# A change to a kernel

A Trainium2 kernel in raw Bass. Each change is traced through the code before it is run; then its result is given, and at the end why.

## The inputs

From the reference program:

~~~python
D_MODEL = 1024
BATCH = 1
SEQ = 256
DEPTH = 2
HEAD_DIM = 64
ATTN_HEADS = 8
ATTN_WIDTH = ATTN_HEADS * HEAD_DIM
GLA_HEADS = 4
GLA_DK = 64
GLA_DV = 128
GLA_K_WIDTH = GLA_HEADS * GLA_DK
GLA_V_WIDTH = GLA_HEADS * GLA_DV
GLA_GATE_RANK = 16
GLA_TAU = 16.0
GLA_CHUNK = 64
MIX_WIDTH = ATTN_WIDTH + GLA_V_WIDTH
IN_WIDTH = 3 * ATTN_WIDTH + 2 * GLA_K_WIDTH + 2 * GLA_V_WIDTH + GLA_GATE_RANK
D_FF = -(-8 * D_MODEL // (3 * 256)) * 256
ROPE_THETA = 500000.0
ROPE_DIM = HEAD_DIM // 4
DILATED_PATTERNS = ((128, 1), (512, 4), (2048, 16))
N_PATTERNS = len(DILATED_PATTERNS)
N_KEYS = DILATED_PATTERNS[0][0] // DILATED_PATTERNS[0][1] + 1
Q_BLOCK = 128
RMS_EPS = 1e-6
F32 = jnp.float32
DEPTH_2 = 1
N_HEADS_FOX = 8
N_HEADS_MOBA = 8
FOX_WIDTH = N_HEADS_FOX * HEAD_DIM
MOBA_WIDTH = N_HEADS_MOBA * HEAD_DIM
MIX_WIDTH_2 = FOX_WIDTH + MOBA_WIDTH
IN_WIDTH_2 = 3 * FOX_WIDTH + 3 * MOBA_WIDTH + N_HEADS_FOX
MOBA_BLOCK = 256
MOBA_TOPK = 3
MOBA_Q_CHUNK = 64
TOP_K = 4
def setup_inputs(seed=0):
    out = dict(first_inputs(seed))
    for name, value in second_inputs(seed + 1).items():
        if name != "x":
            out[name + "_2"] = value
    return out
def setup_inputs(seed=0):
    import zlib
    import numpy as np
    out = dict(_drawn_inputs(seed))
    spreads = {}
    factors = {'b_ada_2': 4.525,
     'g_pre_mix_2': 6.004,
     'g_post_mix_2': 5.861,
     'b_forget_2': 8.0,
     'rel_bias_2': 3.91,
     'g_pre_ffn_2': 2.726,
     'g_post_ffn_2': 8.0,
     'b_router_2': 6.478,
     'b_gate_up_2': 8.0,
     'b_down_2': 52.876}
    for name, (base, spread) in spreads.items():
        noise = np.random.default_rng([zlib.crc32(name.encode()), seed]).standard_normal(out[name].shape)
        drawn = base * np.exp(spread * noise) if base else spread * noise
        out[name] = jnp.asarray(drawn.astype(out[name].dtype))
    for name, factor in factors.items():
        out[name] = (out[name] * factor).astype(out[name].dtype)
    return out
~~~

## The kernel

This version passes the check below. Parts that the changes do not touch are left out, as marked.

~~~python
from contextlib import ExitStack
import concourse.bass as bass
import numpy as np
from concourse import mybir
P = 128
S = 256
T = S // P
D = 1024
KD = D // P
L = 2
HD = 64
AH = 8
AW = AH * HD
GH, GDV = 4, 128
GK = GH * HD
GR = 16
TAU = 16.0
F = 2816
FB = F // P
# ... lines 20 to 29 left out
SCALE = HD ** -0.5
# ... lines 31 to 35 left out
BANK = 512
SLOT = 4096
DENSE_SLOTS = 3
RING = 6
IN_CHUNKS, OUT_CHUNKS = 6, 2
GU_CHUNKS = FB // 2
DN_BLOCKS = 3
DN_CHUNKS = -(-FB // DN_BLOCKS)
# ... lines 44 to 67 left out
def constants():
# ... lines 69 to 87 left out
    for t in range(T):
        to = slice(0, P) if t == 0 else slice(P, 3 * P)
# ... lines 90 to 111 left out
    order = part // 2 * NE + e
    c["before_pair"][:] = order[:, None] < order[None, :]
    c["odd"][:, 0] = 2 * LEAD + part % 2
# ... lines 115 to 120 stand in the diff
    ht_act=6, ht_dve=6, gains_ready=1, post_gains=32, gate_weights=48,
    q_proj=1, q_raw=1, q_rot=1, q_ready=1, k_proj=1, k_raw=1, k_rot=1, k_ready=1,
    v_proj=1, v_ready=1, gqk_proj=1, gqk_ready=1, low_proj=1, low_ready=1, z_proj=1, z_step=3,
    decay_sum=1, gv_proj=1, gv_ready=1, gr_proj=1, gr_ready=1,
    scores=AH, logits=AH, probs=AH, probs_t=AH, probs_ready=AH, attended=AH, attn_out=1,
# ... lines 126 to 132 stand in the diff
)
PERG = dict(
    sel_ready=1, selected=1, gathered=2, xt_act=1, xt_dve=1, wt_t=1, wt_ready=1, gu_ready=2, gu_drained=2, clipped=2,
# ... lines 136 to 139 left out
MIX_AT, MIX_TILE = (1, OUT_CHUNKS + 1), (OUT_CHUNKS, OUT_CHUNKS + 1)
DN_TAIL = DN_CHUNKS - 2
DN_AT, DN_TILE = [n + 1 + (n >= DN_TAIL) for n in range(DN_CHUNKS)], (DN_TAIL + 1, DN_CHUNKS + 1)
PRE_MIX, ATTN, GLA, POST_MIX, PRE_FFN, POST_FFN = range(6)
IN_ORDER_2 = (0, 1, 2, 3, 5, 4)
USED_2 = [("q_proj", L, 1), ("k_proj", L, 1), ("v_proj", L, 1), ("q_proj", L, 2), ("v_proj", L, 2)]
# ... lines 146 to 152 stand in the diff
def times(ap, axis, n):
    return ap.unsqueeze(axis).broadcast_to(tuple(ap.shape[:axis]) + (n,) + tuple(ap.shape[axis:]))
def program(nc, A, const, out):
    ctx = ExitStack()
    with ctx:
# ... lines 158 to 167 left out
        HT = sb("HT", [P, KD, S])
        ring = sb("ring", [P, RING, SLOT])
        K = sb("K", [P, NCONST])
        arena = sb("arena", [P, FB * S])
        gla = sb("gla", [P, 7 * 1024])
# ... lines 173 to 179 left out
        LOW = sb("LOW", [GR, S])
# ... lines 181 to 187 left out
        PA, PB, PC, PD = (pb(n) for n in ("PA", "PB", "PC", "PD"))
        def k_(name, rows=P):
# ... lines 190 to 193 left out
        QRAW, KRAW = (ar(1024 * n, 1024).rearrange("p (b s) -> p b s", s=S) for n in (0, 1))
        QT = ar(2048, 1024).rearrange("p (b s) -> p b s", s=S)
        KT = ar(3072, 2048).rearrange("p (h s) -> p h s", s=S)
        gl = lambda a, n: gla[:, a:a + n]
        V = [ar(5120, AW), gl(6656, AW)]
        GKT = gl(0, 1024).rearrange("p (h s) -> p h s", s=S)
        GQ, GB, DIFF, EDEC = (gl(1024 + 512 * n, 512).rearrange("p (a s) -> p a s", a=2) for n in range(4))
        LA = EDEC
        QE = gl(3072, 1024).rearrange("p (u a s) -> p u a s", u=2, a=2)
        KE = ring[:, 5, 1024:3072].rearrange("p (u h s) -> p u h s", u=2, s=S)
        GV, GRS = (gl(4096 + 1024 * n, 1024).rearrange("p (t n) -> p t n", t=T) for n in (0, 1))
        MERGED = ring[:, 5, 0:T * GH * P].rearrange("p (t h n) -> p t h n", t=T, h=GH)
        ACROSS = gl(6144, 512).rearrange("p (h n) -> p h n", h=GH)
# ... lines 207 to 212 stand in the diff
        ASUM = ring[:, 5, 0:3 * D]
        JUNK = [gl(FB * S, D), prob[:, :, :].rearrange("p a n -> p (a n)")[:, 0:D]]
        MINMAX, SUM, RSUM = (soft[:, n, :] for n in range(3))
        QF, KF, VF = (ar(0, 1024).rearrange("p (b s) -> p b s", s=S), ar(1024, 2048).rearrange("p (h s) -> p h s", s=S),
                      [ar(3072 + AW * t, AW) for t in range(T)])
        r5 = lambda a, n: ring[:, 5, a:a + n]
        GATES = [r5(3 * D, D), r5(2 * D, D)]
        QB, KB, VB = (r5(0, 1024).rearrange("p (b s) -> p b s", s=S), r5(1024, 2048).rearrange("p (h s) -> p h s", s=S),
                      [r5(3072 + AW * t, AW) for t in range(T)])
        BIAS_B = gl(0, AH * 3 * P).rearrange("p (h n) -> p h n", h=AH)
        BIAS_F = gl(AH * 3 * P, AH * 3 * P).rearrange("p (h n) -> p h n", h=AH)
# ... lines 224 to 262 left out
        S_ = {}
# ... lines 264 to 280 left out
        wfull = [sem(f"weights_loaded_{s}") for s in range(DENSE_SLOTS)]
# ... lines 282 to 286 left out
        def upto(name, l, k):
            return S_[name], l * PER[name] + k
# ... lines 289 to 292 left out
            return (eng.value_load(items[0:1, LISTED:LISTED + 1], min_val=1, max_val=MIXED),
                    eng.value_load(items[0:1, LISTED + 1:LISTED + 2], min_val=0, max_val=SAME))
# ... lines 295 to 304 stand in the diff
            return stat[:, row, 8 * ev + a:8 * ev + b]
        def of_head(blocks, r):
            return blocks[r * HD:(r + 1) * HD].rearrange("p (a r) s -> p a r s", r=2)[:, :, r, :]
        def attention(h):
            n = h % AH
            q, k, val, bias, pair = (QF, KF, VF, BIAS_F, PC) if h < AH else (QB, KB, VB, BIAS_B, PB)
            return q[:, n // 2, :], k[:, n, :], [x[:, n * HD:(n + 1) * HD] for x in val], bias[:, n, :], pair
        block = ctx.enter_context(nc.Block())
# ... lines 313 to 319 stand in the diff
                return [(w(name)[:, :, n * S:(n + 1) * S], h * KD * S, KD, S)
                        for h, name in enumerate(("w_gate", "w_up"))]
            else:
                n = DN_BLOCKS * (i - IN_CHUNKS - OUT_CHUNKS - GU_CHUNKS)
                rows, width = min(DN_BLOCKS, FB - n), D
                src = w("w_down")[:, n:n + rows, :]
                if rows == 1:
                    return [(src[:, :, h * BANK:(h + 1) * BANK], h * BANK, 1, BANK) for h in range(2)]
            h = rows // 2
            return [(src[:, 0:h, :], 0, h, width), (src[:, h:rows, :], h * width, rows - h, width)]
        @block.sync
        def _(sp):
            sp.dma_start(X[:, :, :], A["x"][0].rearrange("(t p) d -> p t d", p=P)).then_inc(x_loaded, 16)
            with sp.Fori(0, L) as l:
                for i in range(CHUNKS):
                    s = i % DENSE_SLOTS
                    if i >= DENSE_SLOTS:
                        sp.wait_ge(*upto(USED[i - DENSE_SLOTS][0], l, USED[i - DENSE_SLOTS][1]))
                    else:
                        sp.wait_ge(*upto("dn_done", l, DN_AT[DN_CHUNKS - DENSE_SLOTS + i]))
# ... lines 340 to 342 left out
            for i in range(IN_CHUNKS + OUT_CHUNKS):
                s = i % DENSE_SLOTS
                if i >= DENSE_SLOTS:
                    sp.wait_ge(*upto(*USED_2[i - DENSE_SLOTS]))
                else:
                    sp.wait_ge(*upto("dn_done", L, DN_AT[DN_CHUNKS - DENSE_SLOTS + i]))
                name, n = ("w_in_2", IN_ORDER_2[i]) if i < IN_CHUNKS else ("w_out_2", i - IN_CHUNKS)
                src = A[name][0].rearrange("(c p) n -> p c n", p=P)[:, :, n * BANK:(n + 1) * BANK]
                for h in range(2):
                    rows = slice(h * KD // 2, (h + 1) * KD // 2)
# ... lines 353 to 364 left out
            def load_slot(n, src, wait):
                sp.wait_ge(*wait)
                s, rows = EXPERT_SLOT[n % RING], src.shape[1]
# ... lines 368 to 404 left out
        def _(pool):
# ... lines 406 to 425 left out
            with pool.Fori(0, L) as l:
# ... lines 427 to 434 left out
                nc.gpsimd.memset(ring[:, 5, 0:3072], 0.0).then_inc(S_["zeros_set"], 1)
                row = lambda name: A[name][bass.ds(l, 1), :]
                pool.dma_start(WLOW[:, :, :], A["w_in"][bass.ds(l, 1), :, IN_CHUNKS * BANK:]
                               .rearrange("l (c p) n -> p (l c) n", p=P)).then_inc(S_["gate_weights"], 16)
                pool.dma_start(WGU[:, :], A["gla_w_gate_up"][bass.ds(l, 1), :, :].rearrange("l r n -> (l r) n")) \
                    .then_inc(S_["gate_weights"], 16)
                pool.dma_start(BGATE[:, :], row("gla_b_gate").rearrange("l (a p) -> p (l a)", p=P),
                               allow_slow_non_contiguous=True) \
                    .then_inc(S_["gate_weights"], 16)
                pool.dma_start(POSTG[:, 0, :], row("mix_post_norm").broadcast_to((P, D))).then_inc(S_["post_gains"], 16)
                pool.dma_start(POSTG[:, 1, :], row("ffn_post_norm").broadcast_to((P, D))).then_inc(S_["post_gains"], 16)
                for n in range(LEVELS):
                    pool.wait_ge(*upto("gla_decay", l, n + 1))
                    if n >= 2:
                        pool.wait_ge(*upto("gla_scores", l, n))
                    for r in range(2):
                        last = nc.gpsimd.tensor_tensor(of_head(KE[:, n % 2], r), of_head(GKT, r),
                                                       EDEC[r * HD:(r + 1) * HD], ALU.mult)
# ... lines 453 to 466 left out
            for n in range(2):
                pool.dma_start(ADAROWS[:, n * D:(n + 1) * D], A["b_ada_2"][0:1, (3 * n + 2) * D:(3 * n + 3) * D]
                               .broadcast_to((P, D))).then_inc(ada_rows_loaded, 16)
            pool.dma_start(POSTG[:, 0, :], A["g_post_mix_2"].broadcast_to((P, D))).then_inc(gates_loaded, 16)
            pool.dma_start(POSTG[:, 1, :], A["g_post_ffn_2"].broadcast_to((P, D))).then_inc(gates_loaded, 16)
# ... lines 472 to 490 left out
        def _(act):
# ... lines 492 to 510 left out
            def square(src, t, ev, done):
                A_(JUNK[t], src, ACT.Square, scale=D ** -0.5, accum_out=st(0, ev, t, t + 1)).then_inc(S_[done], 1)
# ... lines 513 to 519 left out
            def fill_ht(l, n):
                for half in range(2):
# ... lines 522 to 526 left out
                    for b in range(2):
                        c, src = 4 * half + b, (PA, PB)[half][:, 0, b * S:(b + 1) * S]
                        if l is not L:
                            last = A_((HTC if n == 2 else HT)[:, c, :], src, ACT.Copy, scale=GC[:, n * KD + c:n * KD + c + 1])
                        elif n == 1:
                            last = A_(HT[:, c, :], src, ACT.Copy)
                        else:
                            last = A_(HT[:, c, :], src, ACT.Identity, scale=cols[:, n, c:c + 1], bias=cols[:, n + 1, c:c + 1])
                    last.then_inc(S_["ht_act"], 1)
# ... lines 536 to 542 stand in the diff
                act.wait_ge(*upto("hidden_t", l, i + 1))
                A_(ACTC[:, 2 * i:2 * i + 2, :].rearrange("p f s -> p (f s)"), PB[:, i % 2, :], ACT.Copy) \
                    .then_inc(S_["hidden_coarse"], 1)
            def softmax_exp(h, e, at):
                for t in range(T):
                    part = e[:, 0:P] if t == 0 else e[:, P:3 * P]
                    last = A_(part, part, ACT.Exp, scale=-1.0, bias=MINMAX[:, at + t * AH:at + t * AH + 1],
                              accum_out=SUM[:, at + t * AH:at + t * AH + 1])
                last.then_inc(S_["probs"], 1)
            def decay(l, n):
                act.wait_ge(*upto("gla_diff", l, n + 1))
                A_(DIFF[:, :, :], DIFF[:, :, :], ACT.Abs).then_inc(S_["gla_abs"], 1)
                act.wait_ge(*upto("gla_abs", l, n + 1))
                if n:
                    act.wait_ge(*upto("gla_qe", l, n))
                    act.wait_ge(*upto("gla_ke", l, n))
                A_(EDEC[:, :, :], DIFF[:, :, :], ACT.Exp, scale=-1.0 / TAU).then_inc(S_["gla_decay"], 1)
            act.wait_ge(x_loaded, 16)
            for t in range(T):
# ... lines 562 to 581 stand in the diff
                    last = A_(DIFF[:, a, :], PA[:, 1, a * S:(a + 1) * S], ACT.Abs, bias=BGATE[:, a:a + 1])
                last.then_inc(S_["z_step"], 1)
                act.wait_ge(*upto("z_step", l, 1))
# ... lines 585 to 595 stand in the diff
                    if h + 1 < LEVELS:
                        decay(l, h + 1)
                    act.wait_ge(*upto("probs_t", l, h + 1))
                    if h >= 2:
                        act.wait_ge(*upto("attended", l, h - 1))
                    A_(prob[:, 2 + h % 2, :], PA[:, h % 2, 0:3 * P], ACT.Copy).then_inc(S_["probs_ready"], 1)
                act.wait_ge(*upto("attn_out", l, 1))
                for t in range(T):
                    last = A_(ar(AW * t, AW), XN[:, t, 0:AW], ACT.Square, scale=AW ** -0.5, accum_out=st(0, ATTN, t, t + 1))
                last.then_inc(S_["sq_attn"], 1)
# ... lines 606 to 615 stand in the diff
                    act.wait_ge(*upto("gu_done", l, i + 1))
                    if i:
                        act.wait_ge(*upto("act_done", l, i))
# ... lines 619 to 627 stand in the diff
                A_(modc[:, bass.ds(l, 1), :], PC[:, 0:1, 0:2 * KD], ACT.Copy).then_inc(S_["ada_cols"], 1)
            fill_ht(L, 0)
            def take(pair, done, n, q, k, val, zeros):
                if q is not None:
                    act.wait_ge(*upto("q_proj", L, n))
                    A_(q.rearrange("p b s -> p (b s)"), banks(pair), ACT.Copy, scale=-SCALE).then_inc(S_["q_ready"], 1)
                elif k is not None:
                    act.wait_ge(*upto("k_proj", L, n))
# ... lines 636 to 638 left out
                    last.then_inc(S_["k_ready"], 1)
                else:
                    act.wait_ge(*upto("v_proj", L, n))
                    for t in range(T):
                        last = A_(val[t], pair[:, t, :], ACT.Copy)
                    last.then_inc(S_["v_ready"], 1)
            def take_flipped(n):
                act.wait_ge(flipped_done, n + 1)
                act.wait_ge(gates_biased, 1)
                A_(BIAS_B.rearrange("p h n -> p (h n)")[:, n * D:(n + 1) * D], banks(PD), ACT.Copy).then_inc(bias_b_ready, 1)
# ... lines 649 to 652 left out
            A_(LF[:, 1], LF[:, 1], ACT.Exp, scale=-1.0).then_inc(forget_step, 1)
# ... lines 654 to 656 left out
            A_(DIST, PD[0:AH, 0, :], ACT.Copy).then_inc(dist_copied, 1)
# ... lines 658 to 666 left out
            for h in range(2 * AH):
# ... lines 668 to 672 left out
                A_(prob[:, 2 + h % 2, :], PA[:, h % 2, 0:3 * P], ACT.Copy).then_inc(S_["probs_ready"], 1)
# ... lines 674 to 681 left out
            A_(PARTED.rearrange("p u s -> p (u s)"), PA[:, 1, :], ACT.Copy).then_inc(parted, 1)
# ... lines 683 to 690 left out
            with act.Fori(0, mixed + same) as G:
                act.wait_ge(*pair_("wt_t", G, 1))
                A_(WT, PA[:, 0, 0:S], ACT.Copy).then_inc(S_["wt_ready"], 1)
                for x in range(2):
                    act.wait_ge(*pair_("clipped", G, x + 1))
                    A_(SIG, XG, ACT.Sigmoid, scale=ALPHA).then_inc(S_["sig_ready"], 1)
# ... lines 697 to 702 left out
                A_(YP[:, 0:BANK], PB[:, 0, :], ACT.Copy).then_inc(S_["yp_act"], 1)
            norms(L, 1, [pair_("combined", mixed + same, 0)] * T, POST_FFN, None)
        @block.vector
        def _(dve):
# ... lines 707 to 712 left out
            def normed(l, n, ev, t):
                dve.wait_ge(*upto("rstd_pre", l, T * n + t + 1))
                v.tensor_scalar(XN[:, t, :], X[:, t, :], st(2, ev, t, t + 1), None, ALU.mult).then_inc(S_["pre_ready"], 1)
# ... lines 716 to 726 left out
            def fill_ht(l, n):
                for half in range(2):
# ... lines 729 to 731 left out
                    for b in range(2):
# ... lines 733 to 738 left out
                        else:
                            last = v.tensor_scalar(HT[:, c, :], src, cols[:, n, c:c + 1], cols[:, n + 1, c:c + 1],
                                                   ALU.mult, ALU.add)
                    last.then_inc(S_["ht_dve"], 1)
            def fill_fine(l):
                dve.wait_ge(*upto("ht_dve", l, 6))
                dve.wait_ge(*upto("ht_act", l, 6))
                for c in range(KD):
                    pair, b = (PA, c) if c < KD // 2 else (PB, c - KD // 2)
# ... lines 748 to 753 stand in the diff
                v.tensor_tensor(rest, w, rounding, ALU.subtract).then_inc(S_["w_fine"], 1)
            def modulation(l, some):
                for s in some:
# ... lines 757 to 759 left out
                    if kc == 0:
                        ins = v.tensor_scalar(acc, w, cc[:, 1, kc:kc + 1], None, ALU.mult)
# ... lines 762 to 765 left out
            def hidden_fine(l, i):
                dve.wait_ge(*upto("hidden_coarse", l, i + 1))
                two = slice(2 * i, 2 * i + 2)
                v.tensor_tensor(ACTF[:, two, :].rearrange("p f s -> p (f s)"), PB[:, i % 2, :], ACTC[:, two, :].rearrange("p f s -> p (f s)"),
                                ALU.subtract).then_inc(S_["hidden_fine"], 1)
            def rope(l, raw, rot, cos, sin, tmp, add, ready):
                dve.wait_ge(const_loaded, 16)
                dve.wait_ge(*upto(ready[0] + "_raw", l, 1))
                v.tensor_tensor(tmp, raw, times(k_(cos), 1, 4), ALU.mult).then_inc(S_["dve_step"], 1)
                steps[0] += 1
                dve.wait_ge(*upto(ready[0] + "_rot", l, 1))
                dve.wait_ge(*upto("dve_step", l, steps[0]))
                then(l, v.tensor_tensor(raw, banks(rot).rearrange("p (b s) -> p b s", s=S), times(k_(sin), 1, 4),
                                        ALU.mult))
                add().then_inc(S_[ready], 1)
            def add_q():
                return v.tensor_tensor(QT, QT, QRAW, ALU.add)
            def add_k():
                for r in range(2):
                    rows = slice(r * HD, (r + 1) * HD)
# ... lines 786 to 799 left out
            def attended(l, at, pair, to):
                then(l, v.reciprocal(RSUM[:, at:at + T * AH], SUM[:, at:at + T * AH]))
                for t in range(T):
                    last = v.tensor_tensor(XN[:, t, to:to + AW].rearrange("p (h d) -> p h d", d=HD),
                                           pair[:, t, :].rearrange("p (h d) -> p h d", d=HD),
                                           times(RSUM[:, at + t * AH:at + (t + 1) * AH], 2, HD), ALU.mult)
                return last
            def difference(l, n):
                b = 2 << n
                view = GB.rearrange("p a s -> p (a s)").rearrange("p (m b) -> p m b", b=b)
                if n:
                    dve.wait_ge(*upto("gla_decay", l, n))
# ... lines 812 to 817 stand in the diff
                if n == LEVELS - 1:
                    last = v.tensor_copy(ACROSS, PB[:, 0, :].rearrange("p (h n) -> p h n", h=GH))
                else:
                    m = k_("level")[:, (n % LEVELS) * P:(n % LEVELS + 1) * P].bitcast(U32)
                    for t in range(T):
                        last = v.copy_predicated(MERGED[:, t], times(m, 1, GH),
                                                 PB[:, t, :].rearrange("p (h n) -> p h n", h=GH))
# ... lines 825 to 829 left out
                normed(0, 0, PRE_MIX, t)
            dve.wait_ge(ones_set, 1)
# ... lines 832 to 843 stand in the diff
                    last = v.tensor_scalar(LA[:, a, :], PA[:, 1, a * S:(a + 1) * S], BGATE[:, a:a + 1], 0.0,
                                           ALU.add, ALU.min)
                then(l, last)
                dve.wait_ge(*upto("z_step", l, 3))
                then(l, v.tensor_tensor(LA, LA, DIFF, ALU.subtract))
                for a in range(2):
                    last = v.tensor_tensor_scan(GB[:, a, :], ones[:, 0:1].broadcast_to((P, S)),
                                                LA[:, a, :], 0.0, ALU.mult, ALU.add)
# ... lines 852 to 865 stand in the diff
                        merge(l, n - 1)
                merge(l, LEVELS - 1)
                dve.wait_ge(*upto("attended", l, AH))
                attended(l, 0, PC, 0).then_inc(S_["attn_out"], 1)
# ... lines 870 to 873 left out
                for t in range(T):
                    last = v.tensor_tensor(XN[:, t, AW:D], PD[:, t, :], GRS[:, t, :], ALU.mult)
                dve.wait_ge(*upto("rstd_attn", l, 1))
                dve.wait_ge(*upto("attn_out", l, 1))
                for t in range(T):
                    last = v.tensor_scalar(XN[:, t, 0:AW], XN[:, t, 0:AW], st(2, ATTN, t, t + 1), None, ALU.mult)
                then(l, last)
                dve.wait_ge(*upto("rstd_gla", l, 1))
                for t in range(T):
                    w = XN[:, t, AW:D].rearrange("p (h n) -> p h n", n=GDV)
# ... lines 884 to 894 stand in the diff
                    if i >= 2:
                        dve.wait_ge(*upto("hidden_t", l, i - 1))
# ... lines 897 to 907 stand in the diff
                residual(l, 1, POST_FFN, PRE_MIX)
                assert steps[0] == PER["dve_step"], steps
# ... lines 910 to 938 left out
            v.tensor_tensor(LF[:, 0], LF[:, 0], LF[:, 1], ALU.subtract).then_inc(log_forget, 1)
            dve.wait_ge(forget_sums, 1)
            v.tensor_copy(LF[:, 2], PB[:, 0, 0:T * AH].rearrange("p (t h) -> p t h", t=T)).then_inc(forget_cum, 1)
# ... lines 942 to 960 left out
            attended(L, T * AH, PB, AW).then_inc(S_["mixed_ready"], 1)
# ... lines 962 to 1028 left out
            v.tensor_copy(items[0:1, 0:LISTED], PB[0:1, 0, 4:4 + LISTED]).then_inc(items_ready, 1)
# ... lines 1030 to 1048 left out
            with dve.Fori(0, mixed + same) as G:
                for x in range(2):
# ... lines 1051 to 1054 left out
                    v.scalar_tensor_tensor(XL, XL, 1.0, XG, ALU.add, ALU.mult).then_inc(S_["gated"], 1)
# ... lines 1056 to 1059 left out
                    v.tensor_tensor(ACTV, XL, SIG, ALU.mult).then_inc(S_["actv_ready"], 1)
# ... lines 1061 to 1066 left out
                v.tensor_copy(YP[:, BANK:D], PB[:, 1, :]).then_inc(S_["yp_dve"], 1)
            residual(L, 1, POST_FFN, None)
        @block.tensor
        def _(pe):
# ... lines 1071 to 1074 left out
            def transposes(l, n):
                for t in range(T):
# ... lines 1077 to 1080 left out
                    for c in range(KD):
                        pair, b = (PA, c) if c < KD // 2 else (PB, c - KD // 2)
# ... lines 1083 to 1087 left out
            def ht_ready(l, n, c):
                if c % 4 == 0:
                    pe.wait_ge(*upto("ht_act", l, 2 * n + c // 4 + 1))
                    pe.wait_ge(*upto("ht_dve", l, 2 * n + c // 4 + 1))
            def project_t(l, i, pair, done):
                w = weights(l, i)
                w = w.rearrange("p (c n) -> p c n", n=BANK)
                for b in range(4):
                    for c in range(KD):
                        if i == 0 and b == 0:
                            ht_ready(l, 0, c)
                        last = mm(pair[:, b // 2, (b % 2) * S:(b % 2 + 1) * S], w[:, c, b * P:(b + 1) * P],
                                  HT[:, c, :], start=c == 0, stop=c == KD - 1)
                last.then_inc(S_[done], 1)
            def project(l, i, pair, done):
                w = weights(l, i)
                w = w.rearrange("p (c n) -> p c n", n=BANK)
                for t in range(T):
                    for c in range(KD):
# ... lines 1107 to 1112 stand in the diff
                    w = weights(l, IN_CHUNKS + n).rearrange("p (c n) -> p c n", n=BANK)
                    for t in range(T):
                        for c in range(KD):
                            if n + t == 0:
                                ht_ready(l, 1, c)
                            last = mm((PC, PD)[t][:, n, :], HT[:, c, t * P:(t + 1) * P], w[:, c, :], start=c == 0,
                                      stop=c == KD - 1)
                        if t == T - 1 or n == OUT_CHUNKS - 1:
                            last.then_inc(S_["mix_done"], 1)
            def transpose_hidden(l, i):
# ... lines 1123 to 1129 left out
                last.then_inc(S_["hidden_t"], 1)
            def rotate(l, raw, pair, done):
                for b in range(2):
                    last = mm(pair[:, b, :], k_("rotate"), raw[:, 2 * b:2 * b + 2, :].rearrange("p b s -> p (b s)"),
                              start=True, stop=True)
                last.then_inc(S_[done], 1)
            def score(l, h, q=None, k=None):
                if h >= 2:
                    pe.wait_ge(*upto("logits", l, h - 1))
                q, k = (QT[:, h // 2, :], KT[:, h, :]) if q is None else (q, k)
                for t in range(T):
                    part = slice(0, P) if t == 0 else slice(P, 3 * P)
                    last = mm(PD[:, h % 2, part], q[:, t * P:(t + 1) * P], k[:, 0:(t + 1) * P],
                              start=True, stop=True)
                last.then_inc(S_["scores"], 1)
# ... lines 1145 to 1151 left out
            def attend(l, h, val=None, pair=PC):
                pe.wait_ge(*upto("probs_ready", l, h + 1))
                pt = prob[:, 2 + h % 2, :]
                to = slice(h % AH * HD, (h % AH + 1) * HD)
# ... lines 1156 to 1158 left out
                mm(pair[:, 1, to], pt[:, 2 * P:3 * P], val[1], start=False, stop=True).then_inc(S_["attended"], 1)
            def level(l, n):
                if n >= 0:
                    pe.wait_ge(*upto("gla_qe", l, n + 1))
# ... lines 1163 to 1165 left out
                for h in range(GH):
# ... lines 1167 to 1169 left out
                    for t in range(T):
                        cols = slice(t * P, (t + 1) * P)
                        last = mm(PB[:, t, h * P:(h + 1) * P], k[:, h, cols], q[:, h // 2, cols], start=True, stop=True)
                last.then_inc(S_["gla_scores"], 1)
# ... lines 1174 to 1177 left out
            pe.wait_ge(ones_set, 1)
            with pe.Fori(0, L) as l:
# ... lines 1180 to 1209 stand in the diff
                for h in range(AH):
                    if h + 1 < AH:
                        score(l, h + 1)
# ... lines 1213 to 1218 left out
                for h in range(GH):
                    cols = slice(h * P, (h + 1) * P)
                    mm(PD[:, 0, cols], MERGED[:, 0, h, :], GV[:, 0, cols], start=True, stop=True)
                    mm(PD[:, 1, cols], ACROSS[:, h, :], GV[:, 0, cols], start=True, stop=False)
                    last = mm(PD[:, 1, cols], MERGED[:, 1, h, :], GV[:, 1, cols], start=False, stop=True)
                last.then_inc(S_["gla_done"], 1)
# ... lines 1225 to 1232 stand in the diff
                        acc = (PD, PA)[i % 2][:, t, :].rearrange("p (u n) -> p u n", u=2)
                        rows = slice(t * P, (t + 1) * P)
                        for c in range(KD):
                            if i + t == 0:
                                ht_ready(l, 2, c)
# ... lines 1238 to 1244 stand in the diff
                    if i:
                        transpose_hidden(l, i - 1)
                tail, one, both = DN_BLOCKS * DN_TAIL, ((0,), (1,)), range(T)
                for tiles, blocks in (*((t, range(DN_BLOCKS)) for t in one), (both, range(DN_BLOCKS, tail)),
                                      *((t, range(tail, FB)) for t in one)):
                    if tiles == (1,) and blocks[0] == 0:
                        transpose_hidden(l, GU_CHUNKS - 1)
                    for f in blocks:
                        if f % 2 == 0 and tiles != (1,):
                            pe.wait_ge(*upto("hidden_fine", l, f // 2 + 1))
                        if f == FB - 2 and tiles == (0,):
                            pe.wait_ge(*upto("ada_used", l, ADA_STEPS))
                            for n in range(2):
                                last = mm(PA[:, n, :], ones[:, :], ASUM[:, 2 * D + n * BANK:2 * D + (n + 1) * BANK],
# ... lines 1259 to 1267 stand in the diff
                                acc, at = (PC, PD)[t][:, n, :], slice(n * BANK, (n + 1) * BANK)
                                mm(acc, ACTC[:, f, rows], wc[:, at], start=f == 0, stop=False)
                                mm(acc, ACTC[:, f, rows], wf[:, at], start=False, stop=False)
                                last = mm(acc, ACTF[:, f, rows], wc[:, at], start=False, stop=f == FB - 1)
                        if f == FB - 1 or f % DN_BLOCKS == DN_BLOCKS - 1 and tiles != (0,):
                            last.then_inc(S_["dn_done"], 1)
                pe.wait_ge(*upto("x_ready", l, T + 1))
                for n in range(2 * KD):
                    last = mm(PC[:, 0, n:n + 1], ASUM[:, n * P:(n + 1) * P], ones[:, 0:1], start=True, stop=True)
# ... lines 1277 to 1299 left out
            mm(PD[0:AH, 0, :], REL[:, :], k_("bucket", BUCKETS + 1), start=True, stop=True).then_inc(dist_done, 1)
# ... lines 1301 to 1306 left out
            mm(PB[:, 0, AH:2 * AH], upto_, lf[:, 1, :], start=False, stop=True).then_inc(forget_sums, 1)
            pe.wait_ge(*upto("q_ready", L, 1))
            project(L, 2, PC, "v_proj")
            flip(1)
            pe.wait_ge(*upto("k_ready", L, 1))
            project_t(L, 3, PA, "q_proj")
            flip(2)
            pe.wait_ge(*upto("v_ready", L, 1))
# ... lines 1315 to 1325 left out
            pe.wait_ge(*upto("q_ready", L, 2))
            project_t(L, 5, PA, "k_proj")
            pe.wait_ge(bias_f, 2)
            for h in range(2 * AH):
                if h == 0:
                    score(L, 0, *attention(0)[0:2])
                    pe.wait_ge(*upto("v_ready", L, 2))
                    pe.wait_ge(*upto("k_ready", L, 2))
# ... lines 1334 to 1358 left out
            mm(PB[:, 0, 2:4], ones[:, :], FLAGS, start=True, stop=True).then_inc(places_done, 1)
# ... lines 1360 to 1370 left out
            mm(PB[0:1, 0, 4:4 + LISTED], k_("expert"), PERM, start=True, stop=True).then_inc(items_done, 1)
# ... lines 1372 to 1477 left out
~~~

## The check

Each version is built for the chip and then run in the instruction-level simulator with its race detector on. The run must end, and the outputs must be finite and agree with the reference within bounds. A version can fail by a data race, a semaphore race, a deadlock, NaN or inf, wrong values, a read of memory that it has not written, or a refusal by the build. The simulator fills memory that was never written with NaN and refuses most reads of bytes that still belong to an earlier tile. The race detector takes semaphore waits and drains, with what follows from them, as order. Queue order serves between TensorE's matmuls and transposes, except in the row-tile case below; on another engine it does not order a compute instruction's write after an earlier compute instruction's read, whatever the distance. It also counts as data races, when nothing orders them, two engines on one PSUM bank and 32-partition quadrant, reads included; two matmuls from different row tiles of one tiling mode into one bank and quadrant; and two Pool instructions in which different Q7 cores both read or both write the same 16 partitions, the cores being counted from each operand's start partition. A wait on an engine's compute instruction covers its earlier compute instructions. Most reads of SBUF or PSUM bytes last written under another tensor's name are refused, padding included.

## Change 1, to the kernel above

~~~diff
--- before.py
+++ after.py
@@ -115,6 +115,8 @@
     c["expert"][:, 0] = e
     c["pairs"][:] = np.arange(MIXED) * 2
     return np.concatenate([c[k] for k in CONST], axis=1).astype(np.float32)
+IN_ORDER = (0, 2, 1, 4, 3, 5)
+IN_SPLIT = (1, 3, 5)
 PER = dict(
     x_ready=2 * T, sq_post=2 * T, sq_pre=2 * T, rstd_post=2 * T, rstd_pre=2 * T, pre_ready=2 * T,
     sq_attn=1, sq_gla=1, rstd_attn=1, rstd_gla=1, mixed_ready=1, transposed_a=3, transposed_b=3,
@@ -126,7 +128,7 @@
     gla_diff=LEVELS, gla_abs=LEVELS, gla_decay=LEVELS, gla_qe=LEVELS, gla_ke=LEVELS,
     gla_scores=LEVELS + 1, gla_merged=LEVELS + 1, gla_done=1, gla_square=1, zeros_set=1,
     mix_done=OUT_CHUNKS + 1, dn_done=DN_CHUNKS + 1, gu_done=GU_CHUNKS, silu_done=GU_CHUNKS, act_done=GU_CHUNKS,
-    ht_fine=1, w_coarse=GU_CHUNKS + DN_CHUNKS, w_fine=GU_CHUNKS + DN_CHUNKS, hidden_t=GU_CHUNKS,
+    ht_coarse=1, ht_fine=2, w_coarse=len(IN_SPLIT) + GU_CHUNKS + DN_CHUNKS, w_fine=len(IN_SPLIT) + GU_CHUNKS + DN_CHUNKS, hidden_t=GU_CHUNKS,
     hidden_coarse=GU_CHUNKS, hidden_fine=GU_CHUNKS,
     c_silu=1, ada_used=ADA_STEPS, ada_mod=2, ada_rows=1, ada_cols=1,
     dve_step=12, pool_step=2 + 4 * T,
@@ -146,7 +148,7 @@
 FREED_2 = [("k_proj", L, 2), ("k_proj", L, 2), ("k_proj", L, 2), ("attended", L, 2 * AH),
            ("mix_done", L, MIX_AT[0]), ("mix_done", L, MIX_AT[1])]
 EXPERT_SLOT = [3, 4, 2, 5, 0, 1]
-USED = ([(n, 1) for n in ("q_proj", "k_proj", "v_proj", "gqk_proj", "gv_proj", "gr_proj")]
+USED = ([(n, 1) for n in ("q_proj", "v_proj", "k_proj", "gv_proj", "gqk_proj", "gr_proj")]
         + [("mix_done", n) for n in MIX_AT] + [("gu_done", n + 1) for n in range(GU_CHUNKS)]
         + [("dn_done", PER["dn_done"] + n) for n in DN_AT])
 GAINS = (("mix_pre_norm", 0, KD), ("attn_out_norm", KD, 4), ("gla_out_norm", KD + 4, 4), ("ffn_pre_norm", 2 * KD, KD))
@@ -207,6 +209,8 @@
         HTC, HTF = (rounded(n, [P, KD, S]) for n in ("HT", "XN"))
         ACTC, ACTF = (rounded(n, [P, FB, S]) for n in ("arena", "gla"))
         ring_r = rounded("ring", [P, RING, SLOT])
+        INC = ring_r[:, DENSE_SLOTS + 1, 0:KD * S].rearrange("p (c s) -> p c s", s=S)
+        INF = HTF[:, :, :]
         SG = gl(FB * S, 2 * P * T).rearrange("p (t n) -> p t n", t=T)
         HID = gl(FB * S + 2 * P * T, 4 * P * T).rearrange("p (u t n) -> p u t n", u=2, t=T)
         ADAB = prob[:, :, :].rearrange("p a n -> p (a n)").rearrange("p (u n) -> p u n", u=ADA_BUFFERS)
@@ -295,10 +299,14 @@
         def chunk_loaded(l, i):
             return wfull[i % DENSE_SLOTS], l * (32 * USES) + 32 * (i // DENSE_SLOTS + 1)
         def split(k):
-            i = IN_CHUNKS + OUT_CHUNKS + k
-            width = SLOT if k < GU_CHUNKS else min(DN_BLOCKS, FB - DN_BLOCKS * (k - GU_CHUNKS)) * D
-            return (i, ring[:, i % DENSE_SLOTS, 0:width], ring_r[:, i % DENSE_SLOTS, 0:width],
-                    ring_r[:, DENSE_SLOTS + k % 2, 0:width])
+            if k < len(IN_SPLIT):
+                i, width, to = IN_SPLIT[k], SLOT, DENSE_SLOTS
+            else:
+                n = k - len(IN_SPLIT)
+                i, to = IN_CHUNKS + OUT_CHUNKS + n, DENSE_SLOTS + n % 2
+                width = SLOT if n < GU_CHUNKS else min(DN_BLOCKS, FB - DN_BLOCKS * (n - GU_CHUNKS)) * D
+            return i, ring[:, i % DENSE_SLOTS, 0:width], ring_r[:, i % DENSE_SLOTS, 0:width], ring_r[:, to, 0:width]
+        GU, DN = len(IN_SPLIT), len(IN_SPLIT) + GU_CHUNKS
         def banks(pair):
             return pair[:, :, :].rearrange("p a n -> p (a n)")
         def st(row, ev, a, b):
@@ -313,7 +321,7 @@
         def layer_chunk(l, i):
             w = lambda name: A[name][bass.ds(l, 1), :, :].rearrange("l (c p) n -> p (l c) n", p=P)
             if i < IN_CHUNKS + OUT_CHUNKS:
-                name, n = ("w_in", i) if i < IN_CHUNKS else ("w_out", i - IN_CHUNKS)
+                name, n = ("w_in", IN_ORDER[i]) if i < IN_CHUNKS else ("w_out", i - IN_CHUNKS)
                 src, rows, width = w(name)[:, :, n * BANK:(n + 1) * BANK], KD, BANK
             elif i < IN_CHUNKS + OUT_CHUNKS + GU_CHUNKS:
                 n = i - IN_CHUNKS - OUT_CHUNKS
@@ -536,7 +544,7 @@
             def coarse(l, k):
                 i, w, _, to = split(k)
                 act.wait_ge(*chunk_loaded(l, i))
-                if k >= 2:
+                if i > IN_SPLIT[0] and not GU <= k < GU + 2:
                     act.wait_ge(*upto(USED[i - 2][0], l, USED[i - 2][1]))
                 A_(to, w, ACT.Copy).then_inc(S_["w_coarse"], 1)
             def hidden_coarse(l, i):
@@ -562,20 +570,21 @@
                 square(X[:, t, :], t, PRE_MIX, "sq_pre")
             with act.Fori(0, L) as l:
                 fill_ht(l, 0)
+                act.wait_ge(*upto("ht_act", l, 2))
+                act.wait_ge(*upto("ht_dve", l, 2))
+                A_(INC, HT[:, :, :], ACT.Copy).then_inc(S_["ht_coarse"], 1)
+                coarse(l, 0)
                 act.wait_ge(*upto("q_proj", l, 1))
                 A_(QRAW.rearrange("p b s -> p (b s)"), banks(PC), ACT.Copy).then_inc(S_["q_raw"], 1)
+                act.wait_ge(*upto("v_proj", l, 1))
+                for t in range(T):
+                    last = A_(V[t], PD[:, t, :], ACT.Copy)
+                last.then_inc(S_["v_ready"], 1)
+                coarse(l, 1)
                 act.wait_ge(*upto("k_proj", l, 1))
                 A_(KRAW.rearrange("p b s -> p (b s)"), banks(PA), ACT.Copy).then_inc(S_["k_raw"], 1)
-                act.wait_ge(*upto("v_proj", l, 1))
-                for t in range(T):
-                    last = A_(V[t], PC[:, t, :], ACT.Copy)
-                last.then_inc(S_["v_ready"], 1)
-                act.wait_ge(*upto("gqk_proj", l, 1))
-                A_(GQ.rearrange("p a s -> p (a s)"), PD[:, 0, :], ACT.Copy, scale=SCALE)
-                act.wait_ge(*upto("zeros_set", l, 1))
-                for r in range(2):
-                    last = A_(of_head(GKT, r), PD[r * HD:(r + 1) * HD, 1, :].rearrange("p (a s) -> p a s", s=S), ACT.Copy)
-                last.then_inc(S_["gqk_ready"], 1)
+                act.wait_ge(*upto("gv_proj", l, 1))
+                A_(GV, PC[:, :, :], ACT.Copy).then_inc(S_["gv_ready"], 1)
                 act.wait_ge(*upto("z_proj", l, 1))
                 act.wait_ge(*upto("gate_weights", l, 48))
                 for a in range(2):
@@ -585,11 +594,16 @@
                 A_(DIFF[:, :, :], DIFF[:, :, :], ACT.Exp, scale=-1.0).then_inc(S_["z_step"], 1)
                 act.wait_ge(*upto("z_step", l, 2))
                 A_(DIFF[:, :, :], DIFF[:, :, :], ACT.Ln, bias=1.0).then_inc(S_["z_step"], 1)
-                act.wait_ge(*upto("gv_proj", l, 1))
-                A_(GV, PB[:, :, :], ACT.Copy).then_inc(S_["gv_ready"], 1)
+                coarse(l, 2)
+                decay(l, 0)
+                act.wait_ge(*upto("gqk_proj", l, 1))
+                A_(GQ.rearrange("p a s -> p (a s)"), PB[:, 0, :], ACT.Copy, scale=SCALE)
+                act.wait_ge(*upto("zeros_set", l, 1))
+                for r in range(2):
+                    last = A_(of_head(GKT, r), PB[r * HD:(r + 1) * HD, 1, :].rearrange("p (a s) -> p a s", s=S), ACT.Copy)
+                last.then_inc(S_["gqk_ready"], 1)
                 act.wait_ge(*upto("gr_proj", l, 1))
                 A_(GRS, PC[:, :, :], ACT.Silu).then_inc(S_["gr_ready"], 1)
-                decay(l, 0)
                 for h in range(AH):
                     act.wait_ge(*upto("logits", l, h + 1))
                     softmax_exp(h, prob[:, h % 2, :], h)
@@ -606,10 +620,10 @@
                 act.wait_ge(*upto("gla_done", l, 1))
                 A_(ar(1024, 1024), banks(PD), ACT.Square, scale=GDV ** -0.5).then_inc(S_["gla_square"], 1)
                 fill_ht(l, 1)
-                coarse(l, 0)
+                coarse(l, GU)
                 norms(l, 0, [upto("mix_done", l, n) for n in MIX_TILE], POST_MIX, PRE_FFN)
                 fill_ht(l, 2)
-                coarse(l, 1)
+                coarse(l, GU + 1)
                 act.wait_ge(c_loaded, 16)
                 A_(cc[:, 1, :], cc[:, 0, :], ACT.Silu).then_inc(S_["c_silu"], 1)
                 for i in range(GU_CHUNKS):
@@ -619,9 +633,9 @@
                     A_(SG, (PD, PA)[i % 2][:, :, 0:S], ACT.Silu).then_inc(S_["silu_done"], 1)
                     if i:
                         hidden_coarse(l, i - 1)
-                    coarse(l, i + 2)
+                    coarse(l, GU + i + 2)
                 hidden_coarse(l, GU_CHUNKS - 1)
-                for k in range(GU_CHUNKS + 2, GU_CHUNKS + DN_CHUNKS):
+                for k in range(DN + 2, DN + DN_CHUNKS):
                     coarse(l, k)
                 norms(l, 1, [upto("dn_done", l, PER["dn_done"] + n) for n in DN_TILE], POST_FFN, PRE_MIX)
                 act.wait_ge(*upto("ada_mod", l, 2))
@@ -748,6 +762,9 @@
                     last = v.scalar_tensor_tensor(HTF[:, c, :], pair[:, b // 2, (b % 2) * S:(b % 2 + 1) * S],
                                                   GC[:, 2 * KD + c:2 * KD + c + 1], HTC[:, c, :], ALU.mult, ALU.subtract)
                 last.then_inc(S_["ht_fine"], 1)
+            def rows_fine(l):
+                dve.wait_ge(*upto("ht_coarse", l, 1))
+                v.tensor_tensor(INF, HT[:, :, :], INC, ALU.subtract).then_inc(S_["ht_fine"], 1)
             def fine(l, k):
                 _, w, rest, rounding = split(k)
                 dve.wait_ge(*upto("w_coarse", l, k + 1))
@@ -812,6 +829,13 @@
                 v.tensor_tensor(DIFF.rearrange("p a s -> p (a s)").rearrange("p (m b) -> p m b", b=b), view,
                                 view[:, :, b // 2 - 1:b // 2].broadcast_to(tuple(view.shape)), ALU.subtract) \
                     .then_inc(S_["gla_diff"], 1)
+            def scaled_q(l, n):
+                dve.wait_ge(*upto("gla_decay", l, n + 1))
+                if n == 0:
+                    dve.wait_ge(*upto("gqk_ready", l, 1))
+                if n >= 2:
+                    dve.wait_ge(*upto("gla_scores", l, n))
+                v.tensor_tensor(QE[:, n % 2], GQ, EDEC, ALU.mult).then_inc(S_["gla_qe"], 1)
             def merge(l, n):
                 dve.wait_ge(*upto("gla_scores", l, n + 2))
                 v.memset(wait_col[:, 2:3], 0.0)
@@ -832,12 +856,15 @@
             with dve.Fori(0, L) as l:
                 steps[0] = 0
                 fill_ht(l, 0)
-                rope(l, QRAW, PD, "cos_q", "sin_q", QT, add_q, "q_ready")
+                rows_fine(l)
+                fine(l, 0)
+                rope(l, QRAW, PB, "cos_q", "sin_q", QT, add_q, "q_ready")
+                fine(l, 1)
+                dve.wait_ge(*upto("low_proj", l, 1))
+                v.tensor_copy(LOW[:, :], PA[0:GR, 0, 0:S]).then_inc(S_["low_ready"], 1)
                 dve.wait_ge(*upto("q_ready", l, 1))
                 dve.wait_ge(*upto("zeros_set", l, 1))
-                rope(l, KRAW, PB, "cos_k", "sin_k", QRAW, add_k, "k_ready")
-                dve.wait_ge(*upto("low_proj", l, 1))
-                v.tensor_copy(LOW[:, :], PA[0:GR, 0, 0:S]).then_inc(S_["low_ready"], 1)
+                rope(l, KRAW, PD, "cos_k", "sin_k", QRAW, add_k, "k_ready")
                 dve.wait_ge(*upto("z_step", l, 1))
                 dve.wait_ge(*upto("gate_weights", l, 48))
                 for a in range(2):
@@ -852,14 +879,14 @@
                 last.then_inc(S_["decay_sum"], 1)
                 dve.wait_ge(*upto("decay_sum", l, 1))
                 difference(l, 0)
+                fine(l, 2)
+                scaled_q(l, 0)
                 merge(l, -1)
                 for h in range(AH):
                     logits(l, h, k_("dilated"), h)
                     n = h
-                    dve.wait_ge(*upto("gla_decay", l, n + 1))
-                    if n >= 2:
-                        dve.wait_ge(*upto("gla_scores", l, n))
-                    v.tensor_tensor(QE[:, n % 2], GQ, EDEC, ALU.mult).then_inc(S_["gla_qe"], 1)
+                    if n:
+                        scaled_q(l, n)
                     if n + 1 < LEVELS:
                         difference(l, n + 1)
                     if n:
@@ -884,11 +911,11 @@
                     last = v.tensor_tensor(w, w, times(st(2, GLA, t * GH, (t + 1) * GH), 2, GDV), ALU.mult)
                 last.then_inc(S_["mixed_ready"], 1)
                 fill_ht(l, 1)
-                fine(l, 0)
+                fine(l, GU)
                 residual(l, 0, POST_MIX, PRE_FFN)
                 fill_ht(l, 2)
                 fill_fine(l)
-                fine(l, 1)
+                fine(l, GU + 1)
                 dve.wait_ge(*upto("c_silu", l, 1))
                 for i in range(GU_CHUNKS):
                     dve.wait_ge(*upto("silu_done", l, i + 1))
@@ -897,11 +924,11 @@
                     v.tensor_tensor(HID[:, i % 2], SG, (PD, PA)[i % 2][:, :, S:2 * S], ALU.mult).then_inc(S_["act_done"], 1)
                     if i:
                         hidden_fine(l, i - 1)
-                    fine(l, i + 2)
+                    fine(l, GU + i + 2)
                     modulation(l, range(ADA_STEPS)[ADA_BUFFERS * i:ADA_BUFFERS * (i + 1)])
                 hidden_fine(l, GU_CHUNKS - 1)
                 for i in range(GU_CHUNKS, GU_CHUNKS + DN_CHUNKS - 2):
-                    fine(l, i + 2)
+                    fine(l, GU + i + 2)
                     modulation(l, range(ADA_STEPS)[ADA_BUFFERS * i:ADA_BUFFERS * (i + 1)])
                 dve.wait_ge(*upto("ada_mod", l, 1))
                 v.tensor_copy(ring[:, 5, bass.ds(3 * D - l * D, D)], banks(PA)).then_inc(S_["ada_rows"], 1)
@@ -1107,6 +1134,18 @@
                         last = mm(pair[:, t, :], HT[:, c, t * P:(t + 1) * P], w[:, c, :], start=c == 0,
                                   stop=c == KD - 1)
                 last.then_inc(S_[done], 1)
+            def project_split(l, k, pair, done):
+                pe.wait_ge(*upto("w_fine", l, k + 1))
+                if k == 0:
+                    pe.wait_ge(*upto("ht_fine", l, 1))
+                wf, wc = (w.rearrange("p (c n) -> p c n", n=BANK) for w in split(k)[2:])
+                for t in range(T):
+                    rows = slice(t * P, (t + 1) * P)
+                    for c in range(KD):
+                        mm(pair[:, t, :], INC[:, c, rows], wc[:, c, :], start=c == 0, stop=False)
+                        mm(pair[:, t, :], INC[:, c, rows], wf[:, c, :], start=False, stop=False)
+                        last = mm(pair[:, t, :], INF[:, c, rows], wc[:, c, :], start=False, stop=c == KD - 1)
+                last.then_inc(S_[done], 1)
             def project_out(l):
                 transposes(l, 1)
                 for n in range(OUT_CHUNKS):
@@ -1180,30 +1219,30 @@
                 transposes(l, 0)
                 pe.wait_ge(*upto("ada_cols", l, 1))
                 project_t(l, 0, PC, "q_proj")
-                project_t(l, 1, PA, "k_proj")
+                project_split(l, 0, PD, "v_proj")
                 pe.wait_ge(const_loaded, 16)
                 pe.wait_ge(*upto("q_raw", l, 1))
-                rotate(l, QRAW, PD, "q_rot")
-                project(l, 2, PC, "v_proj")
+                rotate(l, QRAW, PB, "q_rot")
+                project_t(l, 2, PA, "k_proj")
+                project_split(l, 1, PC, "gv_proj")
+                pe.wait_ge(*upto("gate_weights", l, 48))
                 pe.wait_ge(*upto("k_raw", l, 1))
-                rotate(l, KRAW, PB, "k_rot")
-                pe.wait_ge(*upto("q_ready", l, 1))
-                project_t(l, 3, PD, "gqk_proj")
-                pe.wait_ge(*upto("gate_weights", l, 48))
                 for c in range(KD):
                     last = mm(PA[0:GR, 0, 0:S], WLOW[:, c, :], HT[:, c, :], start=c == 0, stop=c == KD - 1)
                 last.then_inc(S_["low_proj"], 1)
-                pe.wait_ge(*upto("k_ready", l, 1))
-                project(l, 4, PB, "gv_proj")
+                pe.wait_ge(*upto("v_ready", l, 1))
+                rotate(l, KRAW, PD, "k_rot")
                 pe.wait_ge(*upto("low_ready", l, 1))
                 for a in range(2):
                     last = mm(PA[:, 1, a * S:(a + 1) * S], WGU[:, a * P:(a + 1) * P], LOW[:, :], start=True, stop=True)
                 last.then_inc(S_["z_proj"], 1)
-                pe.wait_ge(*upto("v_ready", l, 1))
-                project(l, 5, PC, "gr_proj")
+                pe.wait_ge(*upto("q_ready", l, 1))
+                project_t(l, 4, PB, "gqk_proj")
+                pe.wait_ge(*upto("gv_ready", l, 1))
+                project_split(l, 2, PC, "gr_proj")
+                pe.wait_ge(*upto("k_ready", l, 1))
+                score(l, 0)
                 pe.wait_ge(*upto("gqk_ready", l, 1))
-                score(l, 0)
-                pe.wait_ge(*upto("gv_ready", l, 1))
                 level(l, -1)
                 pe.wait_ge(*upto("decay_sum", l, 1))
                 pe.wait_ge(*upto("gr_ready", l, 1))
@@ -1225,8 +1264,8 @@
                 project_out(l)
                 transposes(l, 2)
                 for i in range(GU_CHUNKS):
-                    pe.wait_ge(*upto("w_fine", l, i + 1))
-                    wf, wc = (w.rearrange("p (u c n) -> p c u n", u=2, c=KD) for w in split(i)[2:])
+                    pe.wait_ge(*upto("w_fine", l, GU + i + 1))
+                    wf, wc = (w.rearrange("p (u c n) -> p c u n", u=2, c=KD) for w in split(GU + i)[2:])
                     if i >= 2:
                         pe.wait_ge(*upto("act_done", l, i - 1))
                     for t in range(T):
@@ -1238,7 +1277,7 @@
                             mm(acc, HTC[:, c, rows], wc[:, c], start=c == 0, stop=False)
                             mm(acc, HTC[:, c, rows], wf[:, c], start=False, stop=False)
                         if i + t == 0:
-                            pe.wait_ge(*upto("ht_fine", l, 1))
+                            pe.wait_ge(*upto("ht_fine", l, 2))
                         for c in range(KD):
                             last = mm(acc, HTF[:, c, rows], wc[:, c], start=False, stop=c == KD - 1)
                     last.then_inc(S_["gu_done"], 1)
@@ -1259,9 +1298,9 @@
                                           start=True, stop=True)
                             last.then_inc(S_["ada_mod"], 1)
                         if f % DN_BLOCKS == 0 and tiles != (1,):
-                            pe.wait_ge(*upto("w_fine", l, GU_CHUNKS + f // DN_BLOCKS + 1))
+                            pe.wait_ge(*upto("w_fine", l, DN + f // DN_BLOCKS + 1))
                         wf, wc = (w.rearrange("p (f n) -> p f n", n=D)[:, f % DN_BLOCKS]
-                                  for w in split(GU_CHUNKS + f // DN_BLOCKS)[2:])
+                                  for w in split(DN + f // DN_BLOCKS)[2:])
                         for t in tiles:
                             rows = slice(t * P, (t + 1) * P)
                             for n in range(2):
~~~

### Trace

1. The diff, in order.
 - IN_ORDER, IN_SPLIT: `w_in` chunks are loaded as q, v, k, gv, gqk, gr; chunks 1, 3, 5 are split.
 - PER: `ht_coarse=1`, `ht_fine=2`, three more `w_coarse` and `w_fine`.
 - USED is reordered to match.
 - INC is ring slot 4, columns 0:2048; INF is HTF, over XN.
 - `split` maps k<3 to slot 3; GU=3, DN=14. `layer_chunk` uses IN_ORDER.
 - ACT: the wait in `coarse` changes; INC and three coarse copies are added; V is read from PD, GV from PC, GQ/GKT from PB; `decay(l, 0)` moves above the gqk copies.
 - DVE: `rows_fine`, `scaled_q`, three `fine` calls, rotation banks swapped, LOW copied earlier.
 - PE: `project_split`, a new order of projections, new banks and waits; later indices shift by GU or DN.

2. Counts. DN_CHUNKS is ceil(22/3)=8. ACT runs coarse 0, 1, 2, then 3, 4, then GU+i+2 for i=0..10 (5..15), then DN+2..DN+7 (16..21): 22 calls. PER gives 3+11+8=22. DVE's fine calls reach GU+16+2=21, also 22. `ht_fine` rises once in `rows_fine` and once in `fill_fine`, so the later wait on 2 fits. The counts agree.

3. Do loads overwrite a weight slot in use? Chunk 3 goes to slot 0 and waits for USED[0]=`q_proj`, chunk 0's user. Chunk 4 to slot 1 waits for `v_proj`, chunk 1's user; chunk 5 to slot 2 waits for `k_proj`. Chunks 6, 7, 8 wait for `gv_proj`, `gqk_proj`, `gr_proj`, the users of chunks 3, 4, 5. IN_ORDER maps them to w_in blocks 0, 2, 1, 4, 3, 5, matching the PE calls. Closed.

4. Rounding slots 3 and 4. k=0 writes slot 3 after `fill_ht(l, 0)`, whose transposes follow the last layer's PE reads. k=1 (i=3) waits USED[1]=`v_proj`; k=2 (i=5) waits USED[3]=`gv_proj`: each the previous reader of slot 3. k=3 and k=4 skip the wait but follow `fill_ht(l, 1)`, whose transposes come after `gr_proj` on PE, which ends the reads of slot 3 and INC. k=5 is i=10 and waits USED[8]=`gu_done` 1, the reader of k=3. Ordered.

5. INC and INF. ACT waits for `ht_act` 2 and `ht_dve` 2, so all eight HT columns exist and the transposes have read XN. DVE waits `ht_coarse`, writes INF, increments `ht_fine`; PE waits for 1 at k=0. Attention output overwrites XN only after `attended` AH, which follows the PE's `gr_proj`. Both are written through rounded names and read through them. Closed.

6. PSUM pairs.
 - PB: transposes, drained by the `ht_ready` waits in `project_t(l, 0, PC, ...)`; then q rotation; then gqk after `pe.wait_ge(*upto("q_ready", l, 1))`; then `level(l, -1)` after `gqk_ready`.
 - PD: v, then k rotation after `v_ready`, then score 0 after `k_ready`.
 - PC: q, then gv after `q_raw`, then gr after `gv_ready`; attention stays behind `gr_ready`.
 - PA: k, then low after `k_raw`, then z after `low_ready`.
 Every reuse on PE has a wait on the reader. The Trainium skill's PSUM page says two engines on one bank and quadrant collide even when both read; these pairs pass from one engine to the next by semaphores.

7. Is there a wait cycle? PE's gv needs `w_fine` 2, from DVE's `fine(l, 1)`, after ACT's `coarse(l, 1)`, which needs `v_proj`: earlier on PE. DVE's LOW copy needs `low_proj`, which needs `k_raw` from ACT, reached after `coarse(l, 1)`. PE issues the k rotation before waiting `low_ready`, so DVE's later rope is served. ACT's `decay(l, 0)` needs `gla_diff` 1, which DVE gives after z_step 3 without gqk. gr needs `w_fine` 3, after DVE's `difference(l, 0)`. No cycle in the printed lines.

8. Who reads what gqk copies write? ACT writes GQ and GKT, then `gqk_ready`. GQ is read by DVE's QE product, where `scaled_q` gained `if n == 0: dve.wait_ge(*upto("gqk_ready", l, 1))`. PE reads them behind its own `gqk_ready` wait. GKT has a third reader, Pool: `nc.gpsimd.tensor_tensor(of_head(KE[:, n % 2], r), of_head(GKT, r), EDEC[...], ALU.mult)`.

9. Which wait covers Pool's read of GKT? At n=0 the printed wait is only `pool.wait_ge(*upto("gla_decay", l, n + 1))`; the `gla_scores` wait starts at n=2. Before the change ACT issued the GKT copies with `gqk_ready`, then the z steps, GV, GRS and `decay(l, 0)`. The increment of `gla_decay` was therefore later on ACT than the GKT writes, and a wait on an engine's compute instruction covers its earlier compute instructions. After the change `decay(l, 0)` stands above `act.wait_ge(*upto("gqk_proj", l, 1))`. `gla_decay` reaches l*LEVELS+1 before either GKT copy has been issued.

10. Could an omitted Pool line close it? Lines 427 to 434 come before Pool's memset that increments `zeros_set`. ACT's GKT copies wait for `zeros_set`, so no wait for this layer's copies can stand there without a hang. From the memset to the product everything is printed: memset, DMA issues, then the loop. The DMAs wait for nothing of gqk. At n=1 `gla_decay` 2 does follow the copies on ACT, so the uncovered trip is n=0, in both layers. Pool's read and ACT's write of `of_head(GKT, r)` have no path between them.

11. How would it show first? Pool can start once `decay(l, 0)` ends, while ACT may still wait for gqk, so KE level 0 could come from old GKT contents. The waits on `zeros_set` before the copies suggest that Pool zeroes this buffer first, so finite old bytes are likelier than NaN there, though that memset is not printed. Either way the unordered pair of accesses is present on every schedule.

12. Weighing. Counts, slots, banks, INC/INF and the wait graph close. The certain fault is Pool's n=0 read of GKT against ACT's later copies, since the order once carried by `gla_decay` is gone while only DVE received the replacement wait. A data race report is forecast; wrong level-0 scores would be a consequence.

Verdict before the run: it fails with a data race (chance of passing: 4 in 100).

### Result

The version failed with a data race.

~~~text
RaceCondition: Single-core race (core 0)
WRITE(gla) without proper synchronization with prior op READ(gla) which is Pool instruction #25, but this WRITE is only synchronized with Pool instructions through #19.
Prior Instruction I-1045 :  PL TensorTensor wait:S[gla_decay]>=R[Pool_tmp_1042] out=[dt.float32@ring_set+21504:[[24576, 64], [512, 2], [1, 256]]] in=[dt.float32@gla_set:[[7168, 64], [512, 2], [1, 256]], dt.float32@gla_set+2560:[[7168, 64], [1, 512]]] op=AluOpType.mult 
Current Instruction I-1687 : ACT Activation wait:S[zeros_set]>=R[Activation_tmp_1624] out=[dt.float32@gla_set:[[7168, 64], [512, 2], [1, 256]]] in=[dt.float32@PB_set+512:[[1024, 64], [1, 512]], 0, 1, 0] func=ActivationFunctionType.Copy 
~~~

## Trying a fix

Steps 8 to 10 found it. I-1045 is Pool's r = 0 product, reading `gla_set` under only `gla_decay`; I-1687 is ACT's later r = 0 GKT copy from PB, whose `zeros_set` wait orders Pool through #19 only, so #25 is unordered. Pool needs its own `gqk_ready` wait.

~~~diff
--- before.py
+++ after.py
@@ -452,4 +452,5 @@
                 pool.dma_start(POSTG[:, 0, :], row("mix_post_norm").broadcast_to((P, D))).then_inc(S_["post_gains"], 16)
                 pool.dma_start(POSTG[:, 1, :], row("ffn_post_norm").broadcast_to((P, D))).then_inc(S_["post_gains"], 16)
+                pool.wait_ge(*upto("gqk_ready", l, 1))
                 for n in range(LEVELS):
                     pool.wait_ge(*upto("gla_decay", l, n + 1))
~~~

`gqk_ready` rises on the last GKT copy, so both halves are written before Pool's first product. No new cycle appears: the copies need `gqk_proj` and `zeros_set`, and Pool raises the latter before this wait; `decay(l, 1)`, which needs `gla_ke`, comes after the copies on ACT. The other readers of GQ and GKT already wait. What remains is a fault hidden behind the first, in left-out lines or in the accuracy of the three split projections. Chance of passing: 85 in 100.

The patched version passed the check.

The run confirms that the `gqk_ready` wait closes the race and that no second fault shows in the simulator; the patched version was not run on a chip. It cures the fault: each of Pool's two products at n=0 now follows the GKT copy that it reads. The first, r = 0, reads only its own half of GKT; it also waits for the r = 1 copy, because `gqk_ready` rises only on the last copy. The change stays whole. Only Pool's early start, which was the fault, is given up.

## Why change 1 failed

The rule is that a wait on an engine's compute instruction covers its compute instructions up to the one that raised the semaphore, and nothing issued later. In the passing kernel the GKT copies stood before `decay(l, 0)` on ACT, so Pool's `gla_decay` wait covered them without naming them.

A chip could be harmed too: the Trainium skill's overview says engines run in parallel and synchronize only through semaphores, so KE could be built from GKT bytes not yet replaced. Wrong values on a chip: not run.

The trace in hindsight. The forecast of a data race was right, and by the true cause. Steps 8 to 10 decided it, and they hold but for a word in step 8: Pool is the third engine to read what the gqk copies write, not a third reader of GKT, since DVE's QE product reads only GQ. Recounted: 22 coarse and 22 fine calls, GU=3, DN=14, DN_CHUNKS=8, and slot 3's previous readers. Step 10 handled left-out lines by argument: the copies wait for `zeros_set`, so an earlier Pool wait on them would hang. Step 11's guess that finite old bytes are likelier than NaN is not run. The patched version's pass settles, in the simulator, the bank and wait-cycle questions of steps 6 and 7.

To carry over. When a producer is moved below an instruction whose semaphore used to cover it, list every engine that reads the produced buffer and check each one's wait; here DVE received a `gqk_ready` wait and Pool did not.
